# A change to a kernel

A Trainium2 kernel in Tile. Each change is traced through the code before it is run; then its result is given, and at the end why.

## The inputs

From the reference program:

~~~python
D_MODEL = 2048
BATCH = 1
SEQ = 256
DEPTH = 1
CHUNK = 64
EPS = 1e-6
S5_GROUPS = 32
S5_GROUP_DIM = 16
S5_WIDTH = S5_GROUPS * S5_GROUP_DIM
S5_STATE = 64
S5_DT_MIN = 1e-3
S5_DT_MAX = 1e-1
HG_HEADS = 6
HG_DK = 128
HG_DV = 128
HG_KEY_WIDTH = HG_HEADS * HG_DK
HG_WIDTH = HG_HEADS * HG_DV
ML_HEADS = 4
ML_DH = 192
ML_WIDTH = ML_HEADS * ML_DH
ML_CONV = 4
MIX_WIDTH = S5_WIDTH + HG_WIDTH + ML_WIDTH
N_BRANCH = 3
FFN_DIM = 5632
FFN_CONV = 3
IN_WIDTHS = (S5_WIDTH,
             HG_KEY_WIDTH, HG_KEY_WIDTH,
             HG_WIDTH, HG_WIDTH,
             ML_WIDTH, ML_WIDTH, ML_WIDTH,
             ML_HEADS, ML_HEADS,
             N_BRANCH * D_MODEL)
IN_TOTAL = 12040
kernel_name = "hybrid_s5_hgrn2_mlstm_convffn"
_first_inputs = setup_inputs
_narrow_inputs = setup_inputs
~~~

The reference program's inputs, by name, type and shape:

~~~text
x: float32 [1, 256, 2048]
mix_norm: float32 [1, 2048]
w_in: float32 [1, 2048, 12040]
s5_lam_re: float32 [1, 32, 64]
s5_lam_im: float32 [1, 32, 64]
s5_log_dt: float32 [1, 32]
s5_b_re: float32 [1, 32, 64, 16]
s5_b_im: float32 [1, 32, 64, 16]
s5_c_re: float32 [1, 32, 16, 64]
s5_c_im: float32 [1, 32, 16, 64]
s5_d: float32 [1, 512]
s5_w_glu: float32 [1, 512, 512]
s5_b_glu: float32 [1, 512]
hg_lower_bounds: float32 [1, 768]
hg_norm: float32 [1, 768]
ml_conv_w: float32 [1, 4, 768]
ml_conv_b: float32 [1, 768]
ml_w_qk: float32 [1, 4, 192, 384]
ml_b_ig: float32 [1, 4]
ml_b_fg: float32 [1, 4]
ml_norm: float32 [1, 768]
w_branch: float32 [1, 2048, 2048]
w_out: float32 [1, 2048, 2048]
ffn_norm: float32 [1, 2048]
ffn_w_up: float32 [1, 2048, 11264]
ffn_conv_w: float32 [1, 3, 11264]
ffn_conv_b: float32 [1, 11264]
ffn_w_down: float32 [1, 5632, 2048]
final_norm: float32 [2048]
~~~

## The kernel

This version passes the check below. Parts that the changes do not touch are left out, as marked.

~~~python
import math
from contextlib import ExitStack
import numpy as np
import concourse.bass as bass
import concourse.tile as tile
from concourse import mybir
from concourse._compat import with_exitstack
F32 = mybir.dt.float32
F32R = mybir.dt.float32r
I32 = mybir.dt.int32
AF = mybir.ActivationFunctionType
ALU = mybir.AluOpType
MULT, ADD, SUB, MAX, MIN = ALU.mult, ALU.add, ALU.subtract, ALU.max, ALU.min
LN_EXP = "natural_log_exp_and_others"
TABLES = {AF.Ln: 1, AF.Exp: 1, AF.Sigmoid: 2, AF.Silu: 3, AF.Gelu_apprx_tanh: 4}
P = 128
T = 256
D = 2048
KT = D // P
NT = 2
EPS = 1e-6
S5W, HW, MW = 512, 768, 768
HEADS = 6
MH, MD = 4, 192
FF = 5632
FT = FF // P
RAW = 2112
COLS = {}
def _columns():
    at = 0
    for name, n in (("mix", KT), ("lre", 16), ("lim", 16), ("ldt", 16), ("ffn", KT), ("fin", KT),
                    ("s5d", 4), ("bglu", 4), ("lb", 6), ("hgn", 6), ("cw", 24), ("cb", 6), ("mln", 6),
                    ("fw", 3 * 2 * FT), ("fb", 2 * FT), ("gb", 2)):
        COLS[name] = (at, n)
        at += n
    return at
NCOL = _columns()
class Clock:
    def __init__(self):
        self.t = {"pe": 0.0, "act": 0.0, "dve": 0.0, "pool": 0.0}
        self.table = None
    def run(self, eng, after, cost):
        self.t[eng] = max(self.t[eng], after + 0.07) + cost
        return self.t[eng]
def width(ap):
    n = 1
    for s in ap.shape[1:]:
        n *= s
    return n
@with_exitstack
def hybrid_trunk(ctx: ExitStack, tc: tile.TileContext, a, dbg=None, stop=None):
    nc = tc.nc
    ctx.enter_context(tc.manual_schedule())
    pool = ctx.enter_context(tc.tile_pool(name="sb", bufs=1))
    psum = ctx.enter_context(tc.tile_pool(name="ps", bufs=1, space=bass.MemoryType.PSUM))
    ck = Clock()
    POWERS_AT, SCALED_AT = 34.0, 45.0
    ready = {}
    def sb(shape, dt, tag, bufs=1, name=None):
        return pool.tile(shape, dt, tag=tag, bufs=bufs, name=name or tag)
    def page(i, shape, dt=F32, name=None):
        return pool.tile(shape, dt, tag=f"pg{i}", bufs=1, name=name or f"pg{i}")
    def scratch(shape=(P, T), dt=F32, name="tk"):
        return pool.tile(list(shape), dt, tag="tk", bufs=8, name=name)
    def small(shape, name, dt=F32, bufs=1):
        return pool.tile(list(shape), dt, tag="sm_" + name, bufs=bufs, name=name)
    def main_ps():
        return psum.tile([P, 512], F32, tag="mp", bufs=4, name="mp")
    opened = []
    def ring():
        opened.append([psum.tile([P, 512], F32, tag="xp", bufs=4, name="xp"), False])
        return opened[-1][0]
    def side(n=1):
        while not all(opened[k - 4][1] for k in range(len(opened), len(opened) + n) if k >= 4):
            yield "wait"
        got = []
        for _ in range(n):
            got.append(ring())
        return got if n > 1 else got[0]
    def shut(*banks):
        for b in banks:
            for o in opened[-8:]:
                if o[0] is b:
                    o[1] = True
    def act(out, in_, func, after=0.0, **kw):
        nc.scalar.activation(out=out, in_=in_, func=func, **kw)
        table = TABLES.get(func)
        load = 1.28 if table not in (None, ck.table) else 0.0
        ck.table = table or ck.table
        return ck.run("act", after, 0.18 + 0.00086 * width(in_) + 0.1 * len(kw) + load)
    def cost(eng, n, per):
        return (0.2 if n <= 64 else 0.15 + per * n) if eng == "dve" else 0.35 if n <= 64 else 0.3 + 2 * per * n
    def tt(out, in0, in1, op, after=0.0, eng="dve"):
        e = nc.vector if eng == "dve" else nc.gpsimd
        e.tensor_tensor(out=out, in0=in0, in1=in1, op=op)
        return ck.run(eng, after, cost(eng, width(out), 0.00104))
    def ts(out, in0, s1, op0, s2=None, op1=None, after=0.0, eng="dve"):
        e = nc.vector if eng == "dve" else nc.gpsimd
        if op1 is None:
            e.tensor_scalar(out=out, in0=in0, scalar1=s1, scalar2=None, op0=op0)
        else:
            e.tensor_scalar(out=out, in0=in0, scalar1=s1, scalar2=s2, op0=op0, op1=op1)
        return ck.run(eng, after, cost(eng, width(out), 0.0008))
    def stt(out, in0, s, in1, op0, op1, after=0.0):
        nc.vector.scalar_tensor_tensor(out=out, in0=in0, scalar=s, in1=in1, op0=op0, op1=op1)
        return ck.run("dve", after, cost("dve", width(out), 0.00104))
    def scan(out, d0, d1, init, op0, op1, after=0.0):
        nc.vector.tensor_tensor_scan(out=out, data0=d0, data1=d1, initial=init, op0=op0, op1=op1)
        return ck.run("dve", after, 0.13 + 0.00215 * width(out))
    def mm(out, lhsT, rhs, start, stop, after=0.0):
        nc.tensor.matmul(out, lhsT, rhs, start=start, stop=stop)
        n = width(rhs)
        t = ck.t["pe"]
        cost = 0.004 + 0.000445 * n if lhsT.dtype == F32R else max(0.224, 0.00168 * n)
        if after <= t:
            after = t - 0.07
        return ck.run("pe", after, cost)
    def transpose(out, in_, ident, after=0.0):
        nc.tensor.transpose(out, in_, ident)
        return ck.run("pe", max(after, ck.t["pe"]) - 0.07, 0.11)
    def f32(ap):
        return ap.bitcast(F32)
    def bc(ap, shape):
        return ap.broadcast_to(shape)
    def rsqrt_steps(v, shape, tag, bufs=1):
        r, w = small(shape, tag + "_r", bufs=bufs), small(shape, tag + "_w", bufs=bufs)
        nc.scalar.preload_act_table_set(LN_EXP)
        t = act(w, v, AF.Ln)
        t = act(r, w, AF.Exp, scale=-0.5, after=t)
        yield from until("dve", t)
        stt(w, r, -0.5, r, MULT, MULT)
        tt(w, w, v, MULT)
        return r, stt(r, w, 1.5, r, ADD, MULT)
    cols = sb([P, NCOL], F32, "cols")
    ident = sb([P, P], F32, "ident")
    ones = sb([P, P], F32, "ones")
    eps = sb([P, 1], F32, "eps")
    def col(name, i=0, n=1):
        at, _ = COLS[name]
        return cols[:, at + i:at + i + n]
    HX = sb([P, 2, KT, T], F32R, "HX")
    HH, HL = HX[:, 0], HX[:, 1]
    R1 = sb([P, T], F32, "R1")
    ACC = sb([P, T], F32, "ACC")
    r1c = sb([P, NT], F32, "r1c")
    def half(i, name):
        return pool.tile([P, 8, T], F32, tag=f"m8{i}", bufs=1, name=name)
    jobs = []
    def add_job(src, ncol, subs, need=None, before=None):
        jobs.append(dict(src=src, ncol=ncol, subs=subs, need=need, before=before))
        return jobs[-1]
    def load(job, part=None):
        if "raw" not in job:
            job["raw"] = sb([P, RAW], F32, "raw", bufs=3)
        for i, (c0, n) in enumerate(job.get("pieces") or [(0, job["ncol"])]):
            if part is None or i == part:
                nc.sync.dma_start(out=job["raw"][:, c0:c0 + n], in_=job["src"][:, c0:c0 + n])
    def split(job, c0, n, to=None):
        raw = job["raw"]
        wh = to[0] if to else sb([P, RAW // 2], F32R, "wh", bufs=3)
        wl = to[1] if to else sb([P, RAW // 2], F32R, "wl", bufs=3)
        t = act(wh[:, :n], raw[:, c0:c0 + n], AF.Copy)
        t = tt(wl[:, :n], raw[:, c0:c0 + n], f32(wh[:, :n]), SUB, after=t)
        return wh, wl, t
# ... lines 165 to 167 left out
    def pump(upto=None):
        moved = True
        while moved:
            moved = False
            for g in list(gens):
# ... lines 173 to 180 left out
                except StopIteration:
                    gens.remove(g)
                    moved = True
                    break
    def drain(name, key=None):
        def open_yet():
            return key not in ready if key else any(g[0] == name for g in gens)
        margin[0] = 0.0
        while open_yet():
            before = dict(ck.t)
            pump(upto=name)
            if before == ck.t and open_yet():
                late = max(ck.t.values())
                if min(ck.t.values()) < late:
                    ck.t = dict.fromkeys(ck.t, late)
                else:
                    raise RuntimeError(f"{name} waits for what never comes")
        margin[0] = MARGIN
    def until(eng, t):
        while ck.t[eng] < t + (margin[0] if eng == "pe" else 0.0):
            yield "wait"
    def wait_for(*names):
        while not all(n in ready for n in names):
            yield "wait"
        return max(ready[n] for n in names)
    LOAD, SPLIT, LEAD, MARGIN = 3, 2, 2.25, 0.6
    FIRST = (6.0, 8.5, 9.6, 10.4, 13.0, 15.5, 18.5, 21.0, 24.0, 26.5, 28.5, 31.0)
    def run_jobs():
# ... lines 209 to 212 left out
        def load_to(j):
            while loaded[0] <= min(j, len(jobs) - 1):
                load(jobs[loaded[0]])
                loaded[0] += 1
        def split_to(i):
            while len(parts) <= min(i, len(subs) - 1):
                j, k = subs[len(parts)]
                job = jobs[j]
                load_to(j)
                c0, n, _ = job["subs"][k]
                parts[len(parts)] = split(job, c0, n, job.get("to", {}).get(k))
        def step_all(its):
            left = []
            for it in its:
                try:
                    next(it)
                    left.append(it)
                except StopIteration:
                    pass
            return left
# ... lines 233 to 263 left out
        while late:
            late = step_all(late)
    def form_a(src, moving, evac, nk=KT, need=None, before=None, flush=False, early=False, wide=False):
        st = {}
        def finish():
            yield from evac(st["ps"].rearrange("p (x t) -> p x t", x=2) if wide else st["ps"][:, :T])
            if early:
                shut(st["ps"])
# ... lines 272 to 296 left out
        at = 0
# ... lines 298 to 307 left out
    def form_b(src2, evac, n=T, need=None):
        st = {}
        def sub(k0, first, last):
            def fn(wh, wl):
                if first:
                    st["ps"] = [main_ps(), main_ps()]
                for k in range(4):
                    if k == 2:
                        yield
                    w_h, w_l = wh[:, k * n:(k + 1) * n], wl[:, k * n:(k + 1) * n]
                    b, e = first and k == 0, last and k == 3
                    for i in range(NT):
                        hi, lo = HH[:, k0 + k, i * P:(i + 1) * P], HL[:, k0 + k, i * P:(i + 1) * P]
                        ps = st["ps"][i][:, :n]
                        mm(ps, hi, w_h, b, False)
                        mm(ps, hi, w_l, False, False)
                        mm(ps, lo, w_h, False, e)
                if last:
                    return [lambda i=i: evac(st["ps"][i][:, :n], i) for i in range(NT)]
            return fn
        for c in range(2):
            add_job(src2[c], 8 * n, [(s * 4 * n, 4 * n, sub(8 * c + 4 * s, c + s == 0, c + s == 2)) for s in range(2)],
                    need=need if c == 0 else None)
# ... lines 331 to 353 left out
    def h_parts(k):
        return HX[:, :, k, :]
    def pairs(x):
        return x.rearrange("p (t x) -> p x t", x=2)
    def total(out, ps):
        t = act(out, ps[:, 1], AF.Copy, after=ck.t["pe"] - 2.6)
        return tt(out, ps[:, 0], out, ADD, after=t)
    v = {}
    def project():
        w = a["w_in"]
        n = 0
        def evac_u(m):
            def f(ps):
                yield from wait_for("r1")
                if m == 0:
                    v["u"] = page(7, [P, 4, T], name="u")
                ready[f"u{m}"] = tt(v["u"][:, m, :].rearrange("p (x t) -> p x t", x=2), pairs(ps), pairs(R1), MULT,
                                    after=ck.t["pe"] - 2.6)
            return f
        def evac_act(key, pg, m, count, func):
            def f(ps):
                yield from wait_for("r1")
                if m == 0:
                    v[key] = page(pg, [P, count, T], name=key)
                x = scratch(name="pr")
                tt(x, ps, R1, MULT, after=ck.t["pe"] - 2.6)
                yield
                ready[f"{key}{m}"] = act(v[key][:, m, :], x, func)
            return f
        def evac_tok(key, pg, c, func):
            def f(ps, i):
                yield from wait_for("r1")
                if c == 0 and i == 0:
                    v[key] = page(pg, [P, NT, HW], name=key)
                ready[f"{key}{c}{i}"] = act(v[key][:, i, c * T:(c + 1) * T], ps, func, scale=r1c[:, i:i + 1],
                                            after=ck.t["pe"] - 2.6)
            return f
        def evac_cx(m):
            def f(ps):
                yield from wait_for("r1")
                if m == 0:
                    v["cx"] = page(4, [P, 6, T + 3], name="cx")
                    nc.vector.memset(v["cx"][:, :, 0:3], 0.0)
                ready[f"cx{m}"] = tt(v["cx"][:, m, 3:], ps, R1, MULT, after=ck.t["pe"] - 2.6)
            return f
        def evac_v(c):
            def f(ps, i):
# ... lines 401 to 408 left out
                while at < (c + 1) * T:
                    h, o = divmod(at, MD)
                    m = min(MD - o, (c + 1) * T - at)
                    ready[f"v{c}{i}"] = act(v["v"][:, i, h, o:o + m], ps[:, at - c * T:at - c * T + m], AF.Copy,
                                            scale=r1c[:, i:i + 1], after=ck.t["pe"] - 2.6)
                    at += m
# ... lines 415 to 417 left out
        for m in range(6):
            form_a(w[n], h_parts, evac_act("f", 0, m, 6, AF.Sigmoid), early=m < 2); n += 1
        jobs[6]["need"], jobs[6]["flush"] = ["r1"], 0
        for m in range(6):
            form_a(w[n], h_parts, evac_act("q", 1, m, 6, AF.Silu)); n += 1
        for c in range(3):
            form_b([w[n], w[n + 1]], evac_tok("V", 2, c, AF.Copy)); n += 2
        for m in range(6):
            form_a(w[n], h_parts, evac_cx(m)); n += 1
        form_b([a["w_vg"][0], a["w_vg"][1]], evac_v(0), T + 8)
        for c in range(1, 3):
            form_b([w[n], w[n + 1]], evac_v(c)); n += 2
        tail = n
        n += 12
        return n, tail, evac_tok
    def project_tail(n, evac_tok):
        w = a["w_in"]
        for key, pg, func in (("og", 3, AF.Silu), ("o", 6, AF.Sigmoid)):
            for c in range(3):
                form_b([w[n], w[n + 1]], evac_tok(key, pg, c, func), need=["hg", "hgl"] if c == 0 and key == "og" else None)
                n += 2
    def t16(name, dt=F32):
        return small([P, 16], "s5_" + name, dt)
    def s5_modulus():
        lre, lim = col("lre", 0, 16), col("lim", 0, 16)
        den, dw = t16("den"), t16("dw")
        tt(den, lre, lre, MULT)
        tt(dw, lim, lim, MULT)
        tt(den, den, dw, ADD)
        nc.vector.reciprocal(out=dw, in_=den)
        tt(den, den, dw, MULT)
        ts(den, den, -1.0, MULT, 2.0, ADD)
        tden = tt(den, den, dw, MULT)
        v["den"] = (den, tden)
    def s5_parameters():
# ... lines 453 to 466 left out
        def gt(*k, **kw):
            return tt(*k, eng="pool", **kw)
        def gs(*k, **kw):
            return ts(*k, eng="pool", **kw)
        def over(x, n):
            return bc(x.unsqueeze(1), [P, n, 16])
        def less(r, x, n, parts, m):
            z = small([P, 4, 16], "s5_z")
            gt(z[:, :m], over(n, m), parts, MULT)
            for i in range(m):
                gt(r, x if i == 0 else r, z[:, i], SUB)
# ... lines 478 to 528 left out
        gt(ai, mag, pw[:, 1, 0, :], MULT)
        Bl = page(6, [P, 2, 16, 32], name="s5bl")
        nc.sync.dma_start(out=Bl, in_=a["s5bl"])
        Cr0 = page(12, [P, 2, 16, 32], name="s5craw")
        nc.sync.dma_start(out=Cr0, in_=a["s5c"])
        gs(ar, a0, -1.0, ADD)
        gt(cr, ar, lre, MULT)
# ... lines 536 to 538 left out
        gt(cr, cr, den, MULT, after=tden)
        gt(ci, ai, lre, MULT)
        gt(w, ar, lim, MULT)
        gt(ci, ci, w, SUB)
        gt(ci, ci, den, MULT)
        CB = page(13, [P, 1536], name="s5c")
        CM = page(15, [P, 1024 + P], name="s5ca")
        BA = page(11, [P, 1536], name="s5ba")
        mask = CM[:, 1024:]
        nc.gpsimd.memset(mask, 0.0)
        for b in range(4):
            nc.gpsimd.memset(mask[32 * b:32 * b + 32, 32 * b:32 * b + 32], 1.0)
        v["s5"] = (mag2, pw, Bl, Cr0, (a0, ai), (cr, ci), BA, CB, CM, POWERS_AT)
    def s5():
        mag2, pw, Bl, Cr0, aa, cc, BA, CB, CM, tp = v["s5"]
        Ba, Cw, Ca = (x[:, :1024].rearrange("p (r g n) -> p r g n", r=2, g=16) for x in (BA, CB, CM))
        spare, mask, CBu = BA[:, 1024:], CM[:, 1024:], CB[:, 1024:].rearrange("p (q n) -> p q n", q=4)
        H = T // 2
        def table(i, tm):
            tb = half(i, "s5tab").rearrange("p a t -> p (a t)").rearrange("p (r b t) -> p r b t", r=2, b=8)
            nc.vector.memset(tb[:, 0, :, 0:1], 1.0)
            nc.vector.memset(tb[:, 1, :, 0:1], 0.0)
            for j in range(7):
                n = 1 << j
                c, s = (bc(pw[:, x, j + 1, 8 * i:8 * i + 8].unsqueeze(1).unsqueeze(3), [P, 2, 8, n]) for x in (0, 1))
                old, new, z = tb[:, :, :, 0:n], tb[:, :, :, n:2 * n], tm[:, :, :, :n]
                tt(z, old, s, MULT, after=tp)
                tt(new, old, c, MULT)
                yield
                tt(new[:, 0], new[:, 0], z[:, 1], SUB)
                tt(new[:, 1], new[:, 1], z[:, 0], ADD)
                yield
            return tb
# ... lines 572 to 574 left out
        for i in range(2):
            tabs.append((yield from table(i, tm)))
        z = page(8, [P, 2, 16, 32], name="s5z")
        def times(out, x, s):
            sr, si = (bc(y.unsqueeze(1).unsqueeze(3), [P, 2, 16, 32]) for y in s)
            tt(z, x, si, MULT, after=SCALED_AT)
            yield
            tt(out, x, sr, MULT)
            yield
        yield from times(Ba, Bl, aa)
        tt(Ba[:, 0], Ba[:, 0], z[:, 1], SUB)
        tt(Ba[:, 1], Ba[:, 1], z[:, 0], ADD)
        yield
        yield from times(Cw, Cr0, cc)
        tt(Cw[:, 0], Cw[:, 0], z[:, 1], SUB)
        stt(Cw[:, 1], Cw[:, 1], -1.0, z[:, 0], MULT, SUB)
        yield
        yield from times(Ca, Cw, aa)
        tt(Ca[:, 0], Ca[:, 0], z[:, 1], ADD)
        t = tt(Ca[:, 1], Ca[:, 1], z[:, 0], SUB)
        yield
        yield from until("pe", t)
        bank = yield from side()
        ps = bank.rearrange("p (q n) -> p q n", q=4)
        for q in range(4):
            for r in range(2):
                mm(ps[:, q, :], Bl[:, r, 4 * q:4 * q + 4, :].rearrange("p b n -> p (b n)"),
                   Cw[:, r, 4 * q:4 * q + 4, :].rearrange("p b n -> p (b n)"), r == 0, r == 1)
        tt(CBu, ps, bc(mask.unsqueeze(1), [P, 4, P]), MULT, after=ck.t["pe"])
        shut(bank)
        yield
        yg = v["u"]
        wg, stacked = [], {}
        def stack(q):
            us = page((3, 6)[q % 2], [96, 4, T], F32R, name="s5us")
            bs = page(12, [96, 2, 4, P], F32R, name="s5bs")
            as_ = page(14, [96, 2, 4, P], F32R, name="s5as")
            braw = page(16, [P, 1536], name="s5br")
            thrice = [x[:, :384].rearrange("p (b c n) -> p b c n", b=4, c=3) for x in (spare, braw[:, 1024:])]
            braw = braw[:96, :1024]
            nc.gpsimd.dma_start(out=braw, in_=a["s5b"][:, q])
            uh, ul = scratch(dt=F32R, name="s5uh"), scratch(name="s5ul")
            t = act(uh, v["u"][:, q, :], AF.Copy)
            for r in range(2):
                t2 = act(thrice[r], bc(Ba[:, r, 4 * q:4 * q + 4, :].unsqueeze(2), [P, 4, 3, 32]), AF.Copy)
            yield from until("pe", t2)
            banks = yield from side(2)
            for r in range(2):
                for b in range(4):
                    transpose(banks[r][:96, b * P:(b + 1) * P], thrice[r][:, b].rearrange("p c n -> p (c n)"), ident)
            yield from until("dve", t)
            t = tt(ul, v["u"][:, q, :], f32(uh), SUB)
            for x in (0, 2, 1):
                for b in range(4):
                    part = ul if x == 1 else v["u"][:, q, :]
                    t = act(us[32 * x:32 * x + 32, b, :], part[32 * b:32 * b + 32, :], AF.Copy, after=t if x == 1 else 0.0)
                    yield
            for r in range(2):
                af = as_[:, r].rearrange("p b n -> p (b n)")
                t2 = act(af, banks[r][:96], AF.Copy)
                yield from until("dve", t2)
                t2 = tt(af[64:96], banks[r][64:96], f32(af[64:96]), SUB)
            shut(*banks)
            yield
            bsf = bs.rearrange("p r b n -> p (r b n)")
            t2 = act(bsf, braw, AF.Copy)
            yield from until("dve", t2)
            t2 = tt(bsf[64:96], braw[64:96], f32(bsf[64:96]), SUB)
            stacked[q] = (us, as_, bs, max(t, t2))
            yield
        def emit_bu(q):
            yield from wait_for(f"u{q}")
            yield from stack(q)
            us, as_, bs, t = stacked[q]
            yield from until("pe", t)
            banks = yield from side(2)
            out = [b.rearrange("p (b t) -> p b t", b=4) for b in banks]
            for r in range(2):
                for b in range(4):
                    mm(out[r][:, b, :], as_[:, r, b, :], us[:, b, :H], True, False)
                    mm(out[r][:, b, :], bs[:, r, b, :], us[:, b, H:], False, True)
            return banks, out
        def c_products(q, ss, tdone):
            yield from until("pe", tdone)
            bank = yield from side()
            yps = bank[:, :T].rearrange("p (x t) -> p x t", x=2)
            mm(yps[:, 0, :], CBu[:, q, :], yg[:, q, :H], True, False)
            for r in range(2):
                for b in range(4):
                    mm(yps[32 * b:32 * b + 32, 0, 1:], Ca[:, r, 4 * q + b, :], ss[:, r, b, :H - 1], False, r == 1)
            for r in range(2):
                for b in range(4):
                    mm(yps[32 * b:32 * b + 32, 1, :], Cw[:, r, 4 * q + b, :], ss[:, r, b, :], r == 0, r == 1)
            v["ypre"] = (bank, bank[:, :T], q, ck.t["pe"])
        def skip():
            bank, yps, q, t = v.pop("ypre")
            yield from until("dve", t)
            yield stt(yg[:, q, :], yg[:, q, :], col("s5d", q), yps, MULT, ADD)
            shut(bank)
        bu = yield from emit_bu(0)
        pend = None
        for q in range(4):
            tb = tabs[q // 2]
            cs, sn = (tb[:, x, 4 * (q % 2):4 * (q % 2) + 4, :] for x in (0, 1))
            if pend is not None:
                yield from c_products(*pend)
            banks, out = bu
            m1 = page(8 + q % 2, [P, 2, 4, H], name="s5m1")
            m2 = page(10, [P, 2, 4, H], name="s5m2")
            for m, x in ((m1, cs), (m2, sn)):
                for r in range(2):
                    tt(m[:, r], out[r], x, MULT, after=ck.t["pe"])
                    yield
            shut(*banks)
            if q == 2:
                ready["us2"] = ck.t["dve"]
            if "ypre" in v:
                yield from skip()
            if q < 3:
                bu = yield from emit_bu(q + 1)
            else:
                for j, pg in enumerate((12, 11)):
                    wg.append(page(pg, [P, 1024], name="wglu"))
                    nc.gpsimd.dma_start(out=wg[j], in_=a["w_glu"][:, j * 1024:(j + 1) * 1024])
            tt(m1[:, 0], m1[:, 0], m2[:, 1], ADD)
            yield
            tt(m1[:, 1], m1[:, 1], m2[:, 0], SUB)
            yield
            for r in range(2):
                for b in range(4):
                    blk = 4 * q + b
                    scan(m2[:, r, b, :], bc(mag2[:, blk:blk + 1], [P, H]), m1[:, r, b, :], 0.0, MULT, ADD)
                    yield
            tt(m1, m2, bc(cs.unsqueeze(1), [P, 2, 4, H]), MULT)
            yield
            tt(m2, m2, bc(sn.unsqueeze(1), [P, 2, 4, H]), MULT)
            yield
            tt(m1[:, 0], m1[:, 0], m2[:, 1], SUB)
            yield
            t = tt(m1[:, 1], m1[:, 1], m2[:, 0], ADD)
# ... lines 715 to 718 left out
        yield from until("act", ck.t["dve"])
        t = act(yg, yg, AF.Gelu_apprx_tanh)
        v["yah"] = page(8, [P, 4, T], F32R, name="yah")
        v["yal"] = page(9, [P, 4, T], F32R, name="yal")
# ... lines 723 to 739 left out
    def hgrn():
# ... lines 741 to 747 left out
        tt(t6, t6, lb, MULT, after=t)
# ... lines 749 to 771 left out
        SC = page(10, [P, 12, P], name="sc")
        EB = [page(p, [P, 2, 6 * P], name="hge") for p in (11, 3)]
        KB = [page(p, [P, 12, P], name="kp") for p in (12, 6)]
        SX = page(13, [P, 6, P], name="sx")
        HM = page(16, [P, 7 * 2 * 64 + 2 * P], name="hmask")
        hmask = HM[:, :896].bitcast(I32).rearrange("p (l i t) -> p l i t", l=7, i=2)
        IJ = HM[:, 896:].rearrange("p (i t) -> p i t", i=2)
        nc.gpsimd.dma_start(out=hmask, in_=a["hmask"])
        nc.gpsimd.dma_start(out=IJ, in_=a["ij"])
        KR = KB[0][:, 6:, :]
# ... lines 782 to 796 left out
        def halves(x, B):
            return x.rearrange("p (n r b) -> p n r b", r=2, b=B)
        for lev in range(8):
            B = 1 << lev
            n = N6 // (2 * B)
            E, KP = EB[lev % 2], KB[lev % 2][:, :6, :]
# ... lines 803 to 819 left out
                def parts(x):
                    return x.rearrange("p h (n r b) -> p h n r b", r=2, b=B)
# ... lines 822 to 870 left out
        VR = KR.rearrange("p h t -> p (h t)")
        banks = yield from side(2)
# ... lines 873 to 883 left out
        V, og = v["V"], v["og"]
# ... lines 885 to 887 left out
        banks = yield from side(3)
# ... lines 889 to 919 left out
        ready["yb"] = ck.t["dve"]
    def to_channels(yt, gname, pgh, pgl, key):
        yh = v[key + "h"] = page(pgh, [P, 6, T], F32R, name=key + "h")
        yl = v[key + "l"] = page(pgl, [P, 6, T], F32R, name=key + "l")
# ... lines 924 to 942 left out
    def ml_conv():
        for m in range(6):
            yield from wait_for(f"cx{m}")
            cx = v["cx"]
            cv = scratch(name="cv")
            t = act(cv, cx[:, m, 3:], AF.Identity, scale=col("cw", 4 * m + 3), bias=col("cb", m), after=ready[f"cx{m}"])
            yield from until("dve", t)
            for j in range(3):
                t = stt(cv, cx[:, m, j:j + T], col("cw", 4 * m + j), cv, MULT, ADD)
            yield from until("act", t)
            ready[f"ca{m}"] = act(cx[:, m, 3:], cv, AF.Silu)
            yield
    def ml_gates():
# ... lines 956 to 987 left out
        tt(lf, lf, fg, SUB, after=ta)
        scan(F, bc(ones[0:4, 0:1], [4, T]), lf, 0.0, MULT, ADD)
        yield
        A = ig
# ... lines 992 to 1005 left out
    def ml_head(h):
# ... lines 1007 to 1054 left out
        for i in range(2):
            junk = scratch([P, MD], name="junk")
            act(junk, ps[:, i, 0:MD], AF.Square, accum_out=ssq[:, i:i + 1])
        t = act(dd, ps[:, :, MD], AF.Abs)
# ... lines 1059 to 1069 left out
        shut(bank)
        ready[f"ml{h}"] = t
    def ml_end():
        yield from wait_for(*[f"ml{h}" for h in range(MH)])
        yield from to_channels(v["yct"], "mln", 2, 3, "yc")
        ready["yc"] = ck.t["dve"]
    merged = {}
    def gate_tile(src, m, key, at=None, wide=False):
        def evac(ps):
            if at is None:
                s = scratch(name="gate")
            else:
                if key == "a" and m == 4:
                    yield from wait_for("us2")
                if (m - 4 if key == "a" else m) % 6 == 0:
                    merged["page", key, m // 6] = page(at[m // 6], [P, 6, T], name="gates")
                s = merged["page", key, 0 if key == "a" else m // 6][:, m % 6, :]
            merged[key, m] = s
            if wide:
                total(s, ps)
                tt(s, s, R1, MULT)
            else:
                tt(s, ps, R1, MULT, after=ck.t["pe"] - 2.6)
            yield
            act(s, s, AF.Sigmoid)
        form_a(src, h_parts, evac, wide=wide)
    def branch_job(src, ms, nk, key, need):
        subs = []
        per = max(1, 8 // nk)
        for s0 in range(0, len(ms), per):
            group = ms[s0:s0 + per]
            def fn(wh, wl, group=group):
                yh, yl = v["y" + key + "h"], v["y" + key + "l"]
                out = []
                yield
                for j, m in enumerate(group):
                    ps = main_ps()[:, :T]
                    for k in range(nk):
                        c = (j * nk + k) * P
                        mm(ps, wh[:, c:c + P], yh[:, k, :], k == 0, False)
                        mm(ps, wh[:, c:c + P], yl[:, k, :], False, False)
                        mm(ps, wl[:, c:c + P], yh[:, k, :], False, k == nk - 1)
                    out.append(lambda ps=ps, m=m: evac(ps, m))
                return out
            subs.append((s0 * nk * P, len(group) * nk * P, fn))
        def evac(ps, m):
            s = merged.pop((key, m))
            if key == "a":
                if m % 8 == 0:
                    merged["t", m // 8] = half(m // 8, "merged")
                ready[f"ba{m}"] = tt(merged["t", m // 8][:, m % 8, :], ps, s, MULT, after=ck.t["pe"] - 2.6)
                return
            dst = merged["t", m // 8][:, m % 8, :]
            tt(s, ps, s, MULT, after=ck.t["pe"] - 2.6)
            t = tt(dst, dst, s, ADD)
            yield
            if key == "c":
                if m == 0:
                    v["m"] = [page(p, [P, 2, 3, T], F32R, name="m") for p in (7, 10, 11, 12, 13, 14)]
                x = m_parts(m)
                t = act(x[:, 0], dst, AF.Copy, after=t)
                yield
                tt(x[:, 1], dst, f32(x[:, 0]), SUB, after=t)
        add_job(src, len(ms) * nk * P, subs, need=need)
    def m_parts(k):
        return v["m"][k // 3][:, :, k % 3, :]
    def squares(x, m):
        sq = scratch(name="sq")
        t = act(sq, x, AF.Square)
        if m == 0:
            nc.gpsimd.tensor_copy(out=ACC, in_=sq)
            ck.run("pool", t, 0.3)
        elif m < KT - 1:
            tt(ACC, ACC, sq, ADD, eng="pool", after=t)
        return sq
# ... lines 1145 to 1159 left out
    def table_for_ln():
        nc.scalar.preload_act_table_set(LN_EXP)
    def w_out_tiles():
        def before():
            v["x"] = []
            for i in range(2):
                v["x"].append(half(i, "x2"))
                nc.gpsimd.dma_start(out=v["x"][i], in_=a["x"][:, 8 * i:8 * i + 8, :])
            ready.pop("r1")
# ... lines 1169 to 1179 left out
                    def stats(t=ck.t["act"]):
                        yield from until("pe", t)
                        yield from row_stats([ACC, sq])
                        ready["r2"] = ck.t["dve"]
# ... lines 1184 to 1190 left out
        def conv(ps, ch, keep):
            yield from wait_for("r2")
            up, y = scratch(name="up"), scratch(name="upc")
            total(up, ps)
            tt(up, up, R1, MULT)
            yield
            act(y, up, AF.Identity, scale=col("fw", 3 * ch + 2), bias=col("fb", ch))
            yield
            stt(y[:, 1:], up[:, :T - 1], col("fw", 3 * ch + 1), y[:, 1:], MULT, ADD)
            stt(y[:, 2:], up[:, :T - 2], col("fw", 3 * ch), y[:, 2:], MULT, ADD)
            yield
            keep["y"] = y
        def evac_a(j):
            def f(ps):
                k = {}
                yield from conv(ps, j, k)
                act(k["y"], k["y"], AF.Silu)
                gp["a", j] = k["y"]
            return f
        def evac_b(j):
            def f(ps):
                k = {}
                yield from conv(ps, FT + j, k)
                y = k["y"]
                if j % 3 == 0:
                    gp[j // 3] = page(j // 3, [P, 2, 3, T], F32R, name="g")
                tt(y, y, gp.pop(("a", j)), MULT)
                yield
                x = g_parts(j)
                act(x[:, 0], y, AF.Copy)
                yield
                tt(x[:, 1], y, f32(x[:, 0]), SUB)
# ... lines 1223 to 1226 left out
    def g_parts(k):
        return gp[k // 3][:, :, k % 3, :]
    def w_down_tiles():
        def evac(m):
            def f(ps):
                x = v["x"][m // 8][:, m % 8, :]
                tt(x, x, ps[:, 0], ADD, after=ck.t["pe"] - 2.6)
                tt(x, x, ps[:, 1], ADD)
                yield
                squares(x, m)
                yield
                act(x, x, AF.Copy, scale=col("fin", m))
                if m == KT - 3:
                    gens.append(("r1", rest_means(ck.t["pool"])))
            return f
# ... lines 1242 to 1245 left out
    def rest_means(t):
        yield from until("pe", t)
        bank = yield from side()
        for i in range(NT):
            mm(bank[:, i:i + 1], ACC[:, i * P:(i + 1) * P], ones[:, 0:1], True, True)
        yield
        end["rest"] = small([P, NT], "rest")
        end["rest_at"] = ts(end["rest"], bank[:, :NT], 1.0 / D, MULT, EPS, ADD, after=ck.t["pe"])
        shut(bank)
    def last_tiles():
        kept, order = [], "AAARARARARA"
        hi, lo = (x.rearrange("p k t -> p (k t)") for x in (HH, HL))
        def products(i, k, w_h, w_l, first=False, last=False):
            ps = end[i]
            g = [x[:, i * P:(i + 1) * P] for x in (g_parts(k)[:, 0], g_parts(k)[:, 1])]
            mm(ps, g[0], w_h, first, False)
            if first:
                for c in range(2):
                    mm(ps[:, c * P:(c + 1) * P], v["x"][1][:, 6 + c, i * P:(i + 1) * P], ident, False, False)
            mm(ps, g[0], w_l, False, False)
            mm(ps, g[1], w_h, False, last)
        def sub(n):
            def fn(wh, wl):
# ... lines 1269 to 1273 left out
                for i in range(NT if order[n] == "A" else 1):
                    if i:
                        yield
                    for j, x in enumerate(w):
                        products(i, *x, first=n == 0 and j == 0, last=i == 0 and ends and j == 3)
                    if ends and i == 0:
                        gens.append(("r1", tail(0, ck.t["pe"])))
                if order[n] == "R":
                    kept.extend(w)
                if ends:
                    for j, x in enumerate(kept):
                        yield
                        products(1, *x, last=j == len(kept) - 1)
                return []
            return fn
        def before():
            end["fin"] = page(15, [P, T], name="finr")
            nc.gpsimd.dma_start(out=end["fin"], in_=a["finr"])
        at, n = 0, 0
        while n < len(order):
            m = min(2, len(order) - n)
            job = add_job(a["w_dl"][:, at:at + m * 1024], m * 1024, [(1024 * k, 1024, sub(n + k)) for k in range(m)],
                          before=before if n == 0 else None)
# ... lines 1297 to 1302 left out
    def tail(i, t):
        y = sb([P, RAW], F32, "raw", bufs=3, name="y")
        ps = end[i]
        sq, acc, w, r = scratch(name="sq"), small([P, 1], f"acc{i}"), small([P, 1], f"lw{i}"), small([P, 1], f"lr{i}")
        var = small([P, 1], f"lv{i}")
        t = act(sq, ps, AF.Square, accum_out=acc, after=max(t, end["rest_at"]))
        tv = ts(var, acc, 1.0 / D, MULT, end["rest"][:, i:i + 1], ADD, after=t)
        act(w, acc, AF.Ln, scale=1.0 / D, bias=end["rest"][:, i:i + 1])
        t = act(r, w, AF.Exp, scale=-0.5)
        yield from until("dve", t - 0.5)
        stt(w, r, -0.5, r, MULT, MULT, after=max(t, tv))
        tt(w, w, var, MULT)
        t = stt(r, w, 1.5, r, ADD, MULT)
        queues = (nc.sync, nc.scalar)
        stt(y[:, D - T:D], ps, r[:, 0:1], end["fin"], MULT, MULT)
        queues[1].dma_start(out=a["out"][i, :, D - T:], in_=y[:, D - T:D])
        yield from until("pe", t)
        bank = yield from side()
        R = bank[:, :P]
        mm(R, r[:, 0:1].broadcast_to([P, P]), ident, True, True, after=t)
        t = ck.t["pe"]
        yield from until("dve", t - 0.5)
        at = 0
        for g, n in enumerate((4, 4, 3, 3) if i == 0 else (2, 3, 3, 4, 2)):
            o = at % 8
            tt(y[:, at * P:(at + n) * P].rearrange("p (m t) -> p m t", t=P),
               v["x"][at // 8][:, o:o + n, i * P:(i + 1) * P], bc(R.unsqueeze(1), [P, n, P]), MULT, after=t)
            queues[g % 2].dma_start(out=a["out"][i, :, at * P:(at + n) * P], in_=y[:, at * P:(at + n) * P])
            at += n
            if i == 0:
                yield
        shut(bank)
    def finish():
        drain("r1")
        gens.append(("r1", tail(1, ck.t["pe"])))
        drain("r1")
    def first_norm(load_to, split_to):
        xs = [half(i, "xT") for i in range(2)]
        def piece(p):
            return xs[p // 2][:, 4 * (p % 2):4 * (p % 2) + 4, :]
        nc.gpsimd.memset(ones, 1.0)
        nc.gpsimd.memset(eps, EPS)
        params = s5_parameters()
        next(params)
# ... lines 1347 to 1362 left out
        def square(p):
            sq = page(p, [P, 4, T], name="sq0")
            act(sq, piece(p), AF.Square)
            tt(sq[:, 0:2], sq[:, 0:2], sq[:, 2:4], ADD)
            tt(sq[:, 0], sq[:, 0], sq[:, 1], ADD)
            sums.append(sq[:, 0])
# ... lines 1369 to 1399 left out
        ck.t = {"pe": 6.0, "act": 31.0, "dve": 33.0, "pool": 45.0}
        return sums
    def first_stats(sums):
        yield from until("pe", ck.t["dve"])
        yield from row_stats(sums)
        yield from until("pe", ck.t["dve"])
        bank = yield from side()
        ps = bank[:, :T]
        for i in range(NT):
            transpose(ps[:, i * P:(i + 1) * P], R1[:, i * P:(i + 1) * P], ident)
        yield from until("act", ck.t["pe"])
        ready["r1"] = act(r1c, ps.rearrange("p (i t) -> p i t", i=NT)[:, :, 0], AF.Copy)
        shut(bank)
    def begin(name, g):
        def whole():
            yield from g()
            ready[name + "done"] = max(ck.t.values())
        gens.append((name, whole()))
    n, rest, evac_tok = project()
    def gate_pair(key, base, ms, src, nk, need):
        for m in ms:
            gate_tile(a["w_in"][base + m], m, key, wide=key != "a")
        branch_job(src, ms, nk, key, need)
    for m in range(8):
        gate_tile(a["w_in"][n + m], m, "a", (3, 3) if m >= 4 else None)
    for g in range(2):
        branch_job(a["w_ba"][g], list(range(4 * g, 4 * g + 4)), 4, "a", ["s5"] if g == 0 else None)
    for g in range(2, 4):
        gate_pair("a", n, list(range(4 * g, 4 * g + 4)), a["w_ba"][g], 4, None)
    for m in range(12):
        gate_tile(a["w_in"][n + 16 + m], m, "b", (8, 9), wide=True)
    project_tail(rest, evac_tok)
    for m in range(2):
        gate_tile(a["w_in"][n + 32 + m], m, "c", (15, 9), wide=True)
    for g in range(6):
        branch_job(a["w_bb"][g], [2 * g, 2 * g + 1], 6, "b", ["hg"] if g == 0 else None)
    for g in range(6, 8):
        gate_pair("b", n + 16, [2 * g, 2 * g + 1], a["w_bb"][g], 6, None)
    for m in range(2, 12):
        gate_tile(a["w_in"][n + 32 + m], m, "c", (15, 9), wide=True)
    for g in range(6):
        branch_job(a["w_bc"][g], [2 * g, 2 * g + 1], 6, "c", ["ml"] if g == 0 else None)
# ... lines 1442 to 1459 left out
_NAMES = ("x", "cols", "ident", "ij", "hmask", "cmask", "sel", "s5b", "s5bl", "s5c", "w_in", "w_vg", "w_glu", "w_qk",
          "w_ba", "w_bb", "w_bc", "w_out", "w_up", "w_down", "w_dl", "finr")
def _layouts(i):
    f = np.float32
    def stationary(w):
        k, m = w.shape
        return w.reshape(k // P, P, m // P, P).transpose(2, 1, 0, 3).reshape(m // P, P, k)
    def streamed(w):
        _, n = w.shape
        return w.reshape(2, 8, P, n // T, T).transpose(3, 0, 2, 1, 4).reshape(2 * (n // T), P, 2048)
    def column(x):
        return np.asarray(x).reshape(-1, P).T
# ... lines 1472 to 1474 left out
    at = np.cumsum([0, S5W, HW, HW, HW, HW, MW, MW, MW, MH, MH])
    u, q, fg, iv, og, cx, mv, mo, ig, fo = (w[:, at[n]:at[n + 1]] for n in range(10))
    o["w_in"] = np.concatenate([stationary(u), stationary(fg), stationary(q), streamed(iv), stationary(cx),
                                streamed(mv[:, T:]), streamed(og), streamed(mo), stationary(w[:, at[10]:])])
    o["w_in"][:4] = o["w_in"][:4].reshape(4, P, 4, 512).transpose(2, 1, 0, 3).reshape(4, P, D)
    vg = np.concatenate([mv[:, :T], ig, fo], axis=1)
    o["w_vg"] = vg.reshape(2, 8, P, T + 8).transpose(0, 2, 1, 3).reshape(2, P, 8 * (T + 8))
    o["w_glu"] = np.asarray(i["s5_w_glu"])[0].reshape(4, P, 4, P).transpose(1, 2, 0, 3).reshape(P, 2048)
    wb = np.asarray(i["w_branch"])[0]
    def branch(w, per):
        k = w.shape[0] // P
        return w.reshape(k, P, KT // per, per, P).transpose(2, 1, 3, 0, 4).reshape(KT // per, P, per * k * P)
    o["w_ba"], o["w_bb"], o["w_bc"] = branch(wb[:S5W], 4), branch(wb[S5W:S5W + HW], 2), branch(wb[S5W + HW:], 2)
    o["w_out"] = stationary(np.asarray(i["w_out"])[0])
    up = stationary(np.asarray(i["ffn_w_up"])[0])
    o["w_up"] = up.reshape(2, FT, P, D).transpose(1, 0, 2, 3).reshape(2 * FT, P, D)
    down = np.asarray(i["ffn_w_down"])[0]
    o["w_down"] = stationary(down[:, :D - T])
    o["w_dl"] = down[:, D - T:].reshape(FT, P, T).transpose(1, 0, 2).reshape(P, FT * T)
    o["finr"] = np.broadcast_to(np.asarray(i["final_norm"])[None, D - T:], (P, T))
    qk = np.asarray(i["ml_w_qk"])[0]
    qk = np.concatenate([qk[..., :MD], qk[..., MD + P:], qk[..., MD:MD + P]], axis=-1)
    wq = np.zeros((MH, 2, P, 2 * MD), f)
    for h in range(MH):
        at = 64 * (h % 2)
        wq[h].reshape(2 * P, 2 * MD)[at:at + MD] = qk[h]
    o["w_qk"] = wq.reshape(2, 4, P, 2 * MD).transpose(0, 2, 1, 3)
    b = np.zeros((3, 32, 4, 2, 4, P), f)
    c, bl = np.zeros((P, 2, 16, 32), f), np.zeros((P, 2, 16, 32), f)
    for r, (bn, cn) in enumerate((("s5_b_re", "s5_c_re"), ("s5_b_im", "s5_c_im"))):
        bw, cw = np.asarray(i[bn])[0], np.asarray(i[cn])[0]
        for g in range(32):
            q4, j, e = g // 8, (g % 8) // 2, g % 2
            b[:, 16 * e:16 * e + 16, q4, r, j, 64 * e:64 * e + 64] = bw[g].T
            c[64 * e:64 * e + 64, r, g // 2, 16 * e:16 * e + 16] = cw[g].T
            bl[64 * e:64 * e + 64, r, g // 2, 16 * e:16 * e + 16] = bw[g]
    o["s5b"], o["s5bl"], o["s5c"] = b.reshape(96, 4, 1024), bl, c
    parts = {
        "mix": column(i["mix_norm"][0]), "ffn": column(i["ffn_norm"][0]), "fin": column(i["final_norm"]),
        "lre": column(i["s5_lam_re"][0]), "lim": column(i["s5_lam_im"][0]),
        "ldt": column(np.repeat(np.asarray(i["s5_log_dt"])[0], 64)),
        "s5d": column(i["s5_d"][0]), "bglu": column(i["s5_b_glu"][0]), "lb": column(i["hg_lower_bounds"][0]),
        "hgn": column(i["hg_norm"][0]),
        "cw": np.asarray(i["ml_conv_w"])[0].reshape(4, 6, P).transpose(2, 1, 0).reshape(P, 24),
        "cb": column(i["ml_conv_b"][0]), "mln": column(i["ml_norm"][0]),
        "fw": np.asarray(i["ffn_conv_w"])[0].reshape(3, 2 * FT, P).transpose(2, 1, 0).reshape(P, 6 * FT),
        "fb": column(i["ffn_conv_b"][0]),
    }
    gb = np.zeros((P, 2), f)
    gb[0:4, 0], gb[0:4, 1] = np.asarray(i["ml_b_ig"])[0], np.asarray(i["ml_b_fg"])[0]
    parts["gb"] = gb
    o["cols"] = np.concatenate([parts[n] for n in COLS], axis=1)
    o["ident"] = np.eye(P, dtype=f)
    s = np.arange(P)[:, None]
    t = np.arange(64)[None, :]
    o["ij"] = np.stack([np.eye(P, dtype=f), np.eye(P, dtype=f)[::-1]], axis=1)
    hm = np.stack([((s // (2 * B) == t // B) & (s % (2 * B) < B)) for B in (1, 2, 4, 8, 16, 32, 64)], axis=1)
    o["hmask"] = np.stack([hm, hm[::-1]], axis=2).astype(np.int32)
    o["cmask"] = np.where(np.arange(T)[None, :] >= s, 0.0, -1e4).astype(f)
    sel = np.zeros((P, MH, P), f)
    for h in range(MH):
        sel[h, h, :] = 1.0
    o["sel"] = sel
    return {n: np.ascontiguousarray(o[n]) for n in _NAMES}
def kernel(**inputs):
# ... lines 1540 to 1543 left out
    aps = {n: nc.dram_tensor(n, x.shape, mybir.dt.from_np(x.dtype), kind="ExternalInput").ap() for n, x in arrays.items()}
    aps["out"] = nc.dram_tensor("out_0_dram", (NT, P, D), F32, kind="ExternalOutput").ap()
# ... lines 1546 to 1552 left out
~~~

## The check

Each version is built for the chip and then run in the instruction-level simulator with its race detector on. The run must end, and the outputs must be finite and agree with the reference within bounds. A version can fail by a data race, a semaphore race, a deadlock, NaN or inf, wrong values, a read of memory that it has not written, or a refusal by the build. The simulator fills memory that was never written with NaN and refuses most reads of bytes that still belong to an earlier tile. Tile gives a tile its slot at its first write; tiles of one tag take their slots in the order in which the code first writes them, while other ready work may be reordered; a deadlock over slots is found when the kernel is built.

## Change 1, to the kernel above

~~~diff
--- before.py
+++ after.py
@@ -432,7 +432,7 @@
         return n, tail, evac_tok
     def project_tail(n, evac_tok):
         w = a["w_in"]
-        for key, pg, func in (("og", 3, AF.Silu), ("o", 6, AF.Sigmoid)):
+        for key, pg, func in (("og", 3, AF.Silu), ("o", 8, AF.Sigmoid)):
             for c in range(3):
                 form_b([w[n], w[n + 1]], evac_tok(key, pg, c, func), need=["hg", "hgl"] if c == 0 and key == "og" else None)
                 n += 2
@@ -692,6 +692,7 @@
                 yield from skip()
             if q < 3:
                 bu = yield from emit_bu(q + 1)
+                ready[f"us{q + 1}used"] = ck.t["pe"]
             else:
                 for j, pg in enumerate((12, 11)):
                     wg.append(page(pg, [P, 1024], name="wglu"))
@@ -1081,6 +1082,8 @@
             else:
                 if key == "a" and m == 4:
                     yield from wait_for("us2")
+                if key == "b" and m == 0:
+                    yield from wait_for("us3used")
                 if (m - 4 if key == "a" else m) % 6 == 0:
                     merged["page", key, m // 6] = page(at[m // 6], [P, 6, T], name="gates")
                 s = merged["page", key, 0 if key == "a" else m // 6][:, m % 6, :]
@@ -1287,6 +1290,7 @@
                 return []
             return fn
         def before():
+            ck.table = TABLES[AF.Ln]
             end["fin"] = page(15, [P, T], name="finr")
             nc.gpsimd.dma_start(out=end["fin"], in_=a["finr"])
         at, n = 0, 0
@@ -1309,7 +1313,6 @@
         tv = ts(var, acc, 1.0 / D, MULT, end["rest"][:, i:i + 1], ADD, after=t)
         act(w, acc, AF.Ln, scale=1.0 / D, bias=end["rest"][:, i:i + 1])
         t = act(r, w, AF.Exp, scale=-0.5)
-        yield from until("dve", t - 0.5)
         stt(w, r, -0.5, r, MULT, MULT, after=max(t, tv))
         tt(w, w, var, MULT)
         t = stt(r, w, 1.5, r, ADD, MULT)
@@ -1321,7 +1324,6 @@
         R = bank[:, :P]
         mm(R, r[:, 0:1].broadcast_to([P, P]), ident, True, True, after=t)
         t = ck.t["pe"]
-        yield from until("dve", t - 0.5)
         at = 0
         for g, n in enumerate((4, 4, 3, 3) if i == 0 else (2, 3, 3, 4, 2)):
             o = at % 8
@@ -1329,8 +1331,6 @@
                v["x"][at // 8][:, o:o + n, i * P:(i + 1) * P], bc(R.unsqueeze(1), [P, n, P]), MULT, after=t)
             queues[g % 2].dma_start(out=a["out"][i, :, at * P:(at + n) * P], in_=y[:, at * P:(at + n) * P])
             at += n
-            if i == 0:
-                yield
         shut(bank)
     def finish():
         drain("r1")
@@ -1422,12 +1422,14 @@
         branch_job(src, ms, nk, key, need)
     for m in range(8):
         gate_tile(a["w_in"][n + m], m, "a", (3, 3) if m >= 4 else None)
+    for m in range(6):
+        gate_tile(a["w_in"][n + 16 + m], m, "b", (6, 9), wide=True)
     for g in range(2):
         branch_job(a["w_ba"][g], list(range(4 * g, 4 * g + 4)), 4, "a", ["s5"] if g == 0 else None)
     for g in range(2, 4):
         gate_pair("a", n, list(range(4 * g, 4 * g + 4)), a["w_ba"][g], 4, None)
-    for m in range(12):
-        gate_tile(a["w_in"][n + 16 + m], m, "b", (8, 9), wide=True)
+    for m in range(6, 12):
+        gate_tile(a["w_in"][n + 16 + m], m, "b", (6, 9), wide=True)
     project_tail(rest, evac_tok)
     for m in range(2):
         gate_tile(a["w_in"][n + 32 + m], m, "c", (15, 9), wide=True)
~~~

### Trace

1. The hunks, in the diff's order.
 - `project_tail`: the tile of key `o` moves from tag `pg6` to `pg8`. Its shape is [P, 2, 768] F32, 6144 bytes per partition.
 - `s5`: `ready["us1used"]`, `us2used` and `us3used` are recorded after `emit_bu(q + 1)`. This is host-side bookkeeping.
 - `gate_tile`: for key `b`, m 0, a host-side `wait_for("us3used")` precedes the page.
 - `before` in `last_tiles`: sets `ck.table`, which belongs to the cost clock only.
 - `tail`: two `until` yields and one bare `yield` go. No instruction changes.
 - Job list: gates `b` 0 to 5 move ahead of the first `branch_job` of key `a`, and their page becomes `pg6`. Gates 6 to 11 stay on `pg9`, after the `a` branch.

2. `ck.table = TABLES[AF.Ln]` feeds `load = 1.28 if table not in (None, ck.table)`. It changes estimated times, hence the interleaving, but emits nothing. `TABLES` has the key `AF.Ln`. Closed as to data.

3. `tail` without yields. The removed `until("dve", t - 0.5)` lines are tests on the Python clock. They are not semaphore waits, so no hardware wait goes with them. The operands of `stt(w, r, -0.5, r, ...)` are written just before by `act(r, w, AF.Exp, ...)`, and Tile tracks that dependency. `mm(R, ...)` is emitted before the `tt` that reads `R`, in code order as before. `shut(bank)` still follows the last read. No fault here.

4. Does `us3used` ever appear? The loop `for q in range(4)` takes `if q < 3`. q 0 gives `us1used`, q 1 gives `us2used`, q 2 gives `us3used`, so the name matches. `emit_bu(3)` has by then emitted both the writes of `us` for q 3 and the matmuls that read it. For q 3 the page is `(3, 6)[3 % 2]`, which is `pg6`. A gate tile written after that therefore comes after every s5 reader of `pg6`: `Bl` (last read in the `CBu` matmuls), `us` of q 1 and `us` of q 3. This order holds.

5. Can s5 reach `us3used` while the gate evacuation waits? s5 takes its banks from tag `xp`, while the gates take theirs from `main_ps`, tag `mp`. Nothing printed makes s5 wait for gates `b`. `run_jobs` and `form_a` are partly left out, so how a held evacuation delays later jobs cannot be seen. The existing `us2` wait has the same form, and no printed line makes a cycle here.

6. `gate_tile` indices for key `b`: m 0 gives `at[0]`, now 6, stored under ("page", "b", 0). m 1 to 5 write `[:, m % 6, :]` of it. m 6 gives `at[1]`, 9, and m 7 to 11 write that one. m 12 to 15 come from `gate_pair` with `at` None and use scratch. Each slice is written before it is read. The shape [P, 6, T] F32 is 6144 bytes, equal to the `o` and `kp` tiles, so the tag does not grow.

7. Who reads gates `b` 0 to 5 last? In `branch_job`, `evac` does `s = merged.pop((key, m))` and then `tt(s, ps, s, MULT, ...)` and `tt(dst, dst, s, ADD)`. For m 0 to 5 these sit in the `b` jobs g 0, 1 and 2. The first carries `["hg"]`, and the matmuls read `v["ybh"]` and `v["ybl"]`, the output of `hgrn`. So the `pg6` gate tile cannot be released before hgrn has produced yb.

8. Does anything between need `pg6`? `o` was moved away. `hgrn` still has `KB = [page(p, [P, 12, P], name="kp") for p in (12, 6)]`, so KB[1] is a `pg6` tile with bufs 1. Its loop runs `for lev in range(8)` with `KP = KB[lev % 2][:, :6, :]`. lev 0 takes `pg12`, lev 1 takes `pg6`, lev 2 `pg12`, and lev 7 `pg6`. The write itself stands in lines left out, but KP is the per-level work buffer on odd levels as on even ones.

9. Which of the two `pg6` tiles is written first: KB[1], or the gate page? If KB[1] came first and ended before the gates, there would be no cycle. Slot order within a tag is the order of first write.
 - KB[0] is on `pg12`. `pg12` holds `Cr0` from `s5_parameters`, then `bs` for every q, then `wglu`, whose DMA is issued only at q 3. hgrn can hold `pg12` only after s5 is through with `wglu`. `us3used` is recorded at q 2, well before that.
 - EB[1] is on `pg3`, the page of gates `a` 4 to 7. They are released by the `a` branch evacuations of g 1, whose jobs now follow gates `b` 0 to 5 in the list.
 - So on the printed job order the gate tile gets `pg6` first: matmuls of gates `b` 0 to 5, then branch `a`, then hgrn level 1.

10. The slot chain then reads as follows. KB[1] at level 1 waits for release of the gate page. That release waits for the `b` branch evacuations 0 to 5. Those wait for matmuls on `ybh`/`ybl`. Those wait for the end of hgrn, which needs level 1. This is a cycle. Before the change gates `b` 0 to 5 sat on `pg8`, which the printed lines of hgrn do not take, while `o` on `pg6` was gated by `need=["hg", "hgl"]`.

11. Might the host program stop first? The `wait_for` and `drain` machinery looks at the cost clock and `ready`, not at slots. hgrn emission sets `ready["yb"]` whatever the state of `pg6`. So the emission runs on, and the cycle remains for Tile's slot allocation.

12. `o` on `pg8`: s5 uses `pg8` for `z`, `m1` at even q, and `yah`. `yah` is read inside s5. `o` is written after the jobs of branch `a`, the first of which carries `["s5"]`, so after s5. Whether the left-out mLSTM lines take `pg8` is not shown. That doubt does not alter step 10.

13. Weighing: the clock edits, the tail edits and the `us3used` wait are sound on the printed lines. The move of gates `b` to `pg6` guards against the s5 user of that page but not against hgrn's `kp`. The remaining uncertainty is the unseen write of KP at an odd level. The forecast is a slot deadlock found at the build, ahead of any value comparison.

Verdict before the run: it deadlocks (chance of passing: 7 in 100).

### Result

The version deadlocked.

~~~text
DeadlockException: Deadlock detected!
Tile wqk_5862 (needed by I-5867, InstDMACopy from kernel.py::967) is waiting for a slot of tag 'pg10' of pool 'sb' (bufs=1); all of that tag's slots are held by sc_3952.
Tile raw_4250 (needed by I-4251, InstDMACopy from kernel.py::157) is waiting for a slot of tag 'raw' (without tag= or offset=, a tile's tag is its name) of pool 'sb' (bufs=3); all of that tag's slots are held by raw_4031, raw_4108, raw_4173.
Tile kp_3956 (needed by I-4137, InstTensorTensor from kernel.py::95) is waiting for a slot of tag 'pg6' of pool 'sb' (bufs=1); all of that tag's slots are held by gates_3570.
If the tiles on a line above must be live at the same time, raise bufs= for their tag or give some of them another tag.
  line 1548, in kernel: with tile.TileContext(nc) as tc:
~~~

## Trying a fix

Step 10 found this cycle: kp_3956, needed by I-4137, wants `pg6`, held by gates_3570; the waits on raw_4250 and wqk_5862 likely follow behind it. `kp` must leave `pg6`. `SX` fills half of `pg13`, so the other half can serve; `pg8` likely holds `yah` through branch `a`.

~~~diff
--- before.py
+++ after.py
@@ -773,6 +773,6 @@
         SC = page(10, [P, 12, P], name="sc")
         EB = [page(p, [P, 2, 6 * P], name="hge") for p in (11, 3)]
-        KB = [page(p, [P, 12, P], name="kp") for p in (12, 6)]
-        SX = page(13, [P, 6, P], name="sx")
+        KB = [page(p, [P, 12, P], name="kp") for p in (12, 13)]
+        SX = KB[1][:, 6:, :]
         HM = page(16, [P, 7 * 2 * 64 + 2 * P], name="hmask")
         hmask = HM[:, :896].bitcast(I32).rearrange("p (l i t) -> p l i t", l=7, i=2)
~~~

`KP` takes blocks 0 to 5 and `SX` blocks 6 to 11 of one 6144-byte tile, the size `CB` already gives `pg13`. hgrn then needs nothing that gates `b` hold. The patch assumes that no left-out line uses the upper half of `KB[1]`; such a use would give wrong values. Left-out mLSTM lines that take `pg8` could also meet `o` there. Neither can be excluded, so the chance is moderate. Chance of passing: 60 in 100.

The patched version passed the check.

The pass confirms that taking `kp` off `pg6` removes the deadlock, and that gates `b` 0 to 5 can stay there, ahead of branch `a`. The patch cures the fault for the check; it was not run on a chip. `SX` and the second `kp` now share one slot lifetime. That the upper half of `KB[1]` was free, and that `yah` holds `pg8` through branch `a`, rested in part on left-out lines; the run bears out the first and did not test the second.

## Why change 1 failed

A tag with `bufs=1` has one slot, which passes on only when the holder's last use is done; the message shows such a wait, `kp_3956` for the slot that `gates_3570` holds. So a holder's last reader must not depend on the end of a stage that still has to write a later tile of that tag. Before the change, gates `b` 0 to 5 sat on `pg8`, and `o` followed `kp` on `pg6` behind `need=["hg", "hgl"]`.

On a chip. The build stops while the instructions are being ordered, so no program exists and nothing reaches a chip.

The trace in hindsight. The forecast was right. Step 10 decided it, on steps 7 to 9. Step 8 rested on left-out lines for the KP write; the first message settles that such a write exists, though not its level. Step 5's doubt about the host generators is settled: slot allocation was reached, so no `wait_for` or `drain` stopped first. Step 12 names only readers of `yah` inside s5; `branch_job` reads `v["yah"]` too, in branch `a` jobs that also stand ahead of `o`, so its conclusion is unchanged. Step 12 left open whether unseen lines use `pg8`; the patched version passed with `o` there, so any such use does not clash with it in the check. The pass also bears out step 13 on the clock edits, the `tail` edits and the `us3used` wait, taken together, not each alone. The trace named no second fault, and the run showed none.

To carry over. When a long-lived tile is moved to another single-slot tag and its job is put earlier, list every tile of that tag and check whether the new holder's last reader depends on a stage that first writes a tile of the tag after that holder. A stage that is done with the tag before the holder's first write, as s5 is here, makes no cycle.
